# A change to a kernel

A Trainium2 kernel in Tile for eight cores. Each change is traced through the code before it is run; then its result is given, and at the end why.

## The inputs

From the reference program:

~~~python
D_MODEL = 1024
BATCH = 1
SEQ = 512
DEPTH = 2
N_MIXERS = 2
SB_HEADS = 16
SB_HEAD_DIM = D_MODEL // SB_HEADS
SB_BLOCK = 128
RET_HEADS = 4
RET_QK_DIM = D_MODEL // RET_HEADS
RET_V_DIM = 2 * D_MODEL // RET_HEADS
RET_CHUNK = 128
ROPE_BASE = 10000.0
MLP_HIDDEN = 4 * D_MODEL
RMS_EPS = 1e-6
GN_EPS = 1e-6
N_SB_LAYERS = (DEPTH + N_MIXERS - 1) // N_MIXERS
N_RET_LAYERS = DEPTH // N_MIXERS
kernel_name = "hybrid_stickbreaking_retention_trunk"
F32 = jnp.float32
_drawn_inputs = setup_float32
def setup_float32(seed: int = 0) -> dict:
    key = jax.random.key(0)
    ks = jax.random.split(key, 11)
    def w(k, shape, fan_in):
        return jax.random.normal(k, shape, F32) * (fan_in ** -0.5)
    def gain(k, shape):
        return 1.0 + 0.05 * jax.random.normal(k, shape, F32)
    return {
        "x": jax.random.normal(ks[0], (BATCH, SEQ, D_MODEL), F32),
        "w_sb_in": w(ks[1], (N_SB_LAYERS, D_MODEL, 3 * D_MODEL), D_MODEL),
        "w_sb_out": w(ks[2], (N_SB_LAYERS, D_MODEL, D_MODEL), D_MODEL),
        "w_ret_in": w(ks[3], (N_RET_LAYERS, D_MODEL, 6 * D_MODEL), D_MODEL),
        "w_ret_out": w(ks[4], (N_RET_LAYERS, 2 * D_MODEL, D_MODEL), 2 * D_MODEL),
        "g_mix": gain(ks[5], (DEPTH, D_MODEL)),
        "g_mlp": gain(ks[6], (DEPTH, D_MODEL)),
        "w_mlp_up": w(ks[7], (DEPTH, D_MODEL, MLP_HIDDEN), D_MODEL),
        "w_mlp_down": w(ks[8], (DEPTH, MLP_HIDDEN, D_MODEL), MLP_HIDDEN),
        "g_final": gain(ks[9], (D_MODEL,)),
    }
def setup_float32(seed=0):
    import zlib
    import numpy as np
    out = dict(_drawn_inputs(seed))
    spreads = {}
    factors = {}
    for name, (base, spread) in spreads.items():
        noise = np.random.default_rng([zlib.crc32(name.encode()), seed]).standard_normal(out[name].shape)
        drawn = base * np.exp(spread * noise) if base else spread * noise
        out[name] = __import__('jax').numpy.asarray(drawn.astype(out[name].dtype))
    for name, factor in factors.items():
        out[name] = (out[name] * factor).astype(out[name].dtype)
    return out
def setup_inputs():
    return {k: jnp.asarray(v).astype(jnp.bfloat16) for k, v in setup_float32(0).items()}
~~~

## The kernel

This version passes the check below.

~~~python
import ml_dtypes
import numpy as np
from concourse import bass, mybir
from concourse.replica_groups import get_cc_xor_peer_info
BF = mybir.dt.bfloat16
F16 = mybir.dt.float16
F32 = mybir.dt.float32
ACT = mybir.ActivationFunctionType
ALU = mybir.AluOpType
G8 = [list(range(8))]
NG, TG, TO = 2, 256, 32
LAST = ((0, 16), (16, 16))
EPS = 1e-6
def input_shard_spec():
    mesh = ("core_a", "core_b", "hbm")
    return {"w_mlp_up": (None, None, mesh), "w_mlp_down": (None, mesh, None)}
def _tables():
    inv = 1.0 / (10000.0 ** np.linspace(0.0, 1.0, 128))
    per = np.zeros((8, 128, 768 + 512), np.float64)
    for c in range(8):
        h, s = c // 2, c % 2
        lg = np.log1p(-(2.0 ** (-5.0 - h)))
        tok = [np.array([64 * i + 32 * (s ^ w) + j for i in range(4) for j in range(32)]) for w in range(2)]
        at = 0
        for g in range(NG):
            for j in range(2 * g + 2):
                key = tok[j % 2] + TG * (j // 2)
                rel = (tok[0] + TG * g)[None, :] - key[:, None]
                per[c, :, at : at + 128] = np.where(rel >= 0, np.exp(lg * np.maximum(rel, 0)) / 16.0, 0.0)
                at += 128
        for g in range(NG):
            a = (tok[0] + TG * g)[None, :] * inv[:, None]
            per[c, :, 768 + 256 * g : 768 + 256 * g + 128] = np.cos(a)
            per[c, :, 768 + 256 * g + 128 : 768 + 256 * g + 256] = np.sin(a)
    sel = np.zeros((8, 128, 2, TO))
    for c in range(8):
        sel[c, 32 * (c % 4) + np.arange(TO), c // 4, np.arange(TO)] = 1.0
    return per.reshape(1024, 1280).astype(ml_dtypes.bfloat16), sel.reshape(1024, 2 * TO).astype(ml_dtypes.bfloat16)
def kernel(tc, ins, outs):
    nc = tc.nc
    per_d, sel_d = [nc.inline_tensor(a, name=n) for a, n in zip(_tables(), ("t_per", "t_sel"))]
    x, out = ins["x"][0], outs[0][0]
    pid = nc.partition_id()
    par = pid % 2
    head = pid // 2
    def dep(a, b):
        tc.add_manual_dep(a.ins, b.ins.name, mybir.DependencyInfo(mybir.DependencyClass.Sync, mybir.DependencyReason.DATA), reason="pace")
    with tc.sbuf_pool(name="cst", bufs=1) as cp, tc.sbuf_pool(name="wts", bufs=1) as wp, tc.sbuf_pool(name="act", bufs=1) as ap, tc.sbuf_pool(name="tmp", bufs=2) as tp, tc.psum_pool(name="ps", bufs=8) as pp, tc.manual_schedule():
        def ps(shape, dt=F32):
            return pp.tile(shape, dt, name="bank", tag="bank")
        xt = [ap.tile([128, 1024], BF, name=f"x{b}") for b in range(4)]
        cb = cp.tile([128, 384], BF, name="cb")
        ch = cp.tile([128, 256], F16, name="ch")
        onesf = cp.tile([128, 128], F32, name="onesf")
        per = cp.tile([128, 1280], BF, name="per")
        grow = cp.tile([16, 128], BF, name="grow")
        grow2 = cp.tile([24, 128], BF, name="grow2")
        sel = cp.tile([128, 2 * TO], BF, name="sel")
        zero = cp.tile([128, 512], BF, name="zero")
        ident, negmask, onesb = cb[:, 0:128], cb[:, 128:256], cb[:, 256:384]
        tri, nones = ch[:, 0:128], ch[:, 128:256]
        wqkv = wp.tile([128, 3, 8, 128], BF, name="wqkv")
        def load_qkv(i):
            nc.sync.dma_start(out=wqkv[:, i], in_=ins["w_sb_in"][0, :, bass.ds(pid * 128 + 1024 * i, 128)].rearrange("(k p) n -> p k n", p=128))
        nc.vector.memset(zero[:], 0.0)
        nc.vector.memset(onesf[:], 1.0)
        nc.vector.memset(onesb, 1.0)
        nc.vector.memset(nones, -1.0)
        nc.gpsimd.memset(cb[:, 0:256], 0.0)
        nc.gpsimd.affine_select(out=ident, in_=ident, compare_op=ALU.not_equal, fill=1.0, base=0, pattern=[[-1, 128]], channel_multiplier=1)
        nc.sync.dma_start(out=xt[0][:], in_=x[0:128, :])
        nc.sync.dma_start(out=grow[:], in_=ins["g_mix"].rearrange("l (k p) -> (l k) p", p=128))
        nc.scalar.dma_start(out=xt[1][:], in_=x[128:256, :])
        nc.scalar.preload_act_table_set("natural_log_exp_and_others")
        nc.gpsimd.affine_select(out=negmask, in_=negmask, compare_op=ALU.is_gt, fill=-1e30, base=0, pattern=[[1, 128]], channel_multiplier=-1)
        nc.gpsimd.memset(tri, -1.0)
        nc.gpsimd.affine_select(out=tri, in_=tri, compare_op=ALU.is_ge, fill=0.0, base=0, pattern=[[-1, 128]], channel_multiplier=1)
        nc.gpsimd.dma_start(out=grow2[0:16, :], in_=ins["g_mlp"].rearrange("l (k p) -> (l k) p", p=128))
        nc.gpsimd.dma_start(out=grow2[16:24, :], in_=ins["g_final"].rearrange("(k p) -> k p", p=128))
        load_qkv(0)
        load_qkv(1)
        for b in range(2, 4):
            nc.sync.dma_start(out=xt[b][:], in_=x[128 * b : 128 * b + 128, :])
        load_qkv(2)
        nc.sync.dma_start(out=sel[:], in_=sel_d[bass.ds(pid * 128, 128), :])
        chain, gates = [], []
        def paced(dst, src):
            d = nc.sync.dma_start(out=dst, in_=src)
            if len(chain) >= 4:
                dep(d, chain[-4])
            if gates:
                dep(d, gates.pop())
            chain.append(d)
        def chunks(dst, src, ktiles, cols):
            v = src.rearrange("(k p) n -> p k n", p=128)
            n = max(1, 1024 // cols)
            for i in range(0, ktiles, n):
                yield paced(dst[:, i : i + n], v[:, i : i + n])
        def wload(name, src, ktiles, cols):
            t = wp.tile([128, ktiles, cols], BF, name=name, tag=name.rstrip("01"))
            for _ in chunks(t, src, ktiles, cols):
                pass
            return t
        wo = wload("wo", ins["w_sb_out"][0], 8, 1024)
        wup, wdn = [None, None], [None, None]
        wup[0] = wload("wup0", ins["w_mlp_up"][0], 8, 512)
        hbuf = [[ap.tile([128, 8, 8, TO], BF, name=f"hall{l}{g}") for g in range(NG)] for l in range(2)]
        hbuf.append(hbuf[0])
        fin = hbuf[1]
        oall = [ap.tile([128, 8, TO], BF, name=f"oall{g}") for g in range(NG)]
        yall = [ap.tile([128, 4, 2, 4, TO], BF, name=f"yall{g}") for g in range(NG)]
        rcv = [[[ap.tile([128, 8, 4, TO], BF, name=f"rcv{g}{p}") for p in range(2)] for g in range(NG)]] * 2
        kvo = [ap.tile([128, 768], BF, name=f"kvo{g}") for g in range(NG)]
        kvp = [ap.tile([128, 768], BF, name=f"kvp{g}") for g in range(NG)]
        ysend = [ap.tile([128, 4, 2, 4, TO], BF, name=f"ysend{g}") for g in range(NG)]
        fall = [t for l in hbuf[:2] for t in l] + oall + yall + kvp + [t for g in rcv[0] for t in g]
        with tc.collective(replica_groups=G8, shared_outs=[t[:] for t in fall], sems=26) as cc:
            sems = list(cc.sems)
            def bcast(dst, src, **kw):
                s = sems.pop(0)
                inc = cc.remote_dma_broadcast_einops(dst, src, remote_sem=s, **kw)
                cc.wait_inc(s, inc, acquire=[dst])
            gt = cp.tile([128, 40], F32, name="gt")
            def load_gains(src, lo, n):
                gps = ps([128, n], BF)
                nc.tensor.transpose(gps[:], src[:], ident[0:n, 0:n])
                nc.vector.tensor_copy(gt[:, lo : lo + n], gps[:])
            eps = cp.tile([128, 1], F32, name="eps")
            nc.vector.memset(eps[:], EPS)
            def rsqrt(dst, src, scale):
                nc.scalar.activation(dst, src, ACT.Ln, scale=scale, bias=eps[:])
                nc.scalar.activation(dst, dst, ACT.Exp, scale=-0.5)
            def gcol(i):
                return gt[:, 8 * i : 8 * i + 8].unsqueeze(2)
            xT = [ap.tile([128, 8, TG], BF, name=f"xT{g}") for g in range(NG)]
            rsB = [ap.tile([128, TG], F32, name=f"rsB{g}") for g in range(NG)]
            rsc = [ap.tile([128, 2], F32, name=f"rsc{g}") for g in range(2)]
            h = [None, None]
            st = {}
            def load_x(b):
                st["t", b] = [ps([128, 4, 128], BF) for _ in range(2)]
                for k in range(8):
                    nc.tensor.matmul(st["t", b][k // 4][:, k % 4], lhsT=xt[b][:, 128 * k : 128 * k + 128], rhs=ident, is_transpose=True, start=k % 4 == 0, stop=k % 4 == 3)
            def evac_x(b, i, eng, ks=range(4)):
                g, o, t = b // 2, 128 * (b % 2), st["t", b][i]
                if eng is nc.vector:
                    nc.vector.tensor_tensor(xT[g][:, 4 * i : 4 * i + 4, o : o + 128], t[:], gcol(0)[:, 4 * i : 4 * i + 4].to_broadcast([128, 4, 128]), ALU.mult)
                else:
                    for k in ks:
                        nc.scalar.activation(xT[g][:, 4 * i + k, o : o + 128], t[:, k], ACT.Copy, scale=gt[:, 4 * i + k : 4 * i + k + 1])
            def warm(n):
                p = ps([128, 512])
                for i in range(n):
                    nc.tensor.matmul(p[:], lhsT=zero[:, 0:128], rhs=zero[:], start=i == 0, stop=i == n - 1)
            def stats_x(b, eng):
                g = b // 2
                if b % 2 == 0:
                    st["ss", g] = tp.tile([128, 2], F32, name="ss")
                ss = st["ss", g][:, b % 2 : b % 2 + 1]
                junk = tp.tile([128, 1024], BF, name="junk", tag="t2k", bufs=10)
                if eng is nc.scalar:
                    nc.scalar.activation(junk[:], xt[b][:], ACT.Square, accum_out=ss)
                else:
                    eng.tensor_tensor_reduce(junk[:], xt[b][:], xt[b][:], 1.0, 0.0, ALU.mult, ALU.add, ss)
            def stats_r(g):
                rsqrt(rsc[g][:], st["ss", g][:], 1.0 / 1024)
            def stats_d(g):
                for b in range(2):
                    dg = tp.tile([128, 128], F32, name="dg")
                    nc.vector.tensor_scalar(dg[:], ident, rsc[g][:, b : b + 1], None, ALU.mult)
                    st["dg", g, b] = dg
            def spread_x(g):
                rp = ps([128, 2, 128])
                for b in range(2):
                    nc.tensor.matmul(rp[:, b], lhsT=onesf[:], rhs=st["dg", g, b][:], start=b == 0, stop=b == 1)
                nc.scalar.activation(rsB[g][:], rp[:].rearrange("p b n -> p (b n)"), ACT.Copy)
            def proj_qk(g, i):
                if i == 0:
                    st["qk", g] = ps([128, 2, TG])
                p = st["qk", g]
                for k in range(8):
                    nc.tensor.matmul(p[:, i], lhsT=wqkv[:, i, k], rhs=xT[g][:, k], start=k == 0 and i == 0, stop=k == 7 and i == 1)
            def evac_qk(g):
                p = st["qk", g]
                qT = ap.tile([128, TG], BF, name=f"qT{g}")
                kT = ap.tile([128, TG], BF, name=f"kT{g}")
                nc.vector.scalar_tensor_tensor(qT[:], p[:, 0], 0.125, rsB[g][:], ALU.mult, ALU.mult)
                nc.vector.tensor_tensor(kT[:], p[:, 1], rsB[g][:], ALU.mult)
                st["q", g], st["k", g] = qT, kT
            def proj_v(g, b):
                if b == 0:
                    st["pv", g] = ps([128, 2, 128])
                pv = st["pv", g]
                if True:
                    for k in range(8):
                        nc.tensor.matmul(pv[:, b], lhsT=xT[g][:, k, 128 * b : 128 * b + 128], rhs=wqkv[:, 2, k], start=k == 0 and b == 0, stop=k == 7 and b == 1)
            def evac_v(g):
                pv = st["pv", g]
                v = ap.tile([128, 2, 128], BF, name=f"v{g}")
                for b in range(2):
                    nc.vector.tensor_scalar(v[:, b], pv[:, b], rsc[g][:, b : b + 1], None, ALU.mult)
                st["v", g] = v
            def att_blocks(g):
                nj = 2 * g + 2
                return [(j, j // 2, TG * (j % 2), 128 if j == nj - 1 else 0, 128 if j == nj - 1 else TG) for j in range(nj)]
            def att_z(g):
                masks = []
                for b in reversed(range(g + 1)):
                    mine = [e for e in att_blocks(g) if e[1] == b]
                    for hh in range(2):
                        st["z", g, hh, b] = ps([128, 512])
                    for j, _, c, lo, w in mine:
                        for hh in range(2):
                            hp = slice(64 * hh, 64 * hh + 64)
                            z = st["z", g, hh, b]
                            last = j == mine[-1][0]
                            diag = j >= 2 * g
                            nc.tensor.matmul(z[:, c : c + w], lhsT=st["k", j // 2][hp, 128 * (j % 2) : 128 * (j % 2) + 128], rhs=st["q", g][hp, lo:TG], start=j == mine[0][0], stop=last and not diag)
                            if diag:
                                masks.append((z[:, c : c + 128], last))
                for dst, last in masks:
                    nc.tensor.matmul(dst, lhsT=ident, rhs=negmask, start=False, stop=last)
            def bank_width(key):
                return sum(e[4] for e in att_blocks(key[0]) if e[1] == key[2])
            def att_e(*key):
                w = bank_width(key)
                ab = tp.tile([128, 512], F32, name="ab", tag="t2k", bufs=10)
                nc.scalar.activation(ab[:, 0:w], st["z", *key][:, 0:w], ACT.Exp)
                nc.vector.tensor_scalar(ab[:, 0:w], ab[:, 0:w], 2.0**60, None, ALU.min)
                st["ab", *key] = ab
            def att_l(*key):
                w = bank_width(key)
                ab = st["ab", *key]
                nc.scalar.activation(ab[:, 0:w], ab[:, 0:w], ACT.Ln, bias=1.0)
                sp = tp.tile([128, 512], F16, name="sp", bufs=4)
                nc.vector.tensor_tensor(sp[:, 0:w], st["z", *key][:, 0:w], ab[:, 0:w], ALU.max)
                st["sp", *key] = sp
            def att_c(g, hh):
                for b in reversed(range(g + 1)):
                    z = st["z", g, hh, b]
                    mine = [e for e in att_blocks(g) if e[1] == b]
                    w_all = sum(e[4] for e in mine)
                    todo = []
                    for j, _, c, lo, w in mine:
                        for j2, b2, c2, lo2, w2 in att_blocks(g):
                            if j2 >= j:
                                todo.append((z[:, c + lo2 - lo : c + w], tri if j2 == j else nones, st["sp", g, hh, b2][:, c2 : c2 + w2]))
                    for i, (o_, l_, r_) in enumerate(todo):
                        nc.tensor.matmul(o_, lhsT=l_, rhs=r_, start=False, stop=i == len(todo) - 1, skip_group_check=True)
                    a = tp.tile([128, 512], BF, name="a", bufs=4)
                    nc.scalar.activation(a[:, 0:w_all], z[:, 0:w_all], ACT.Exp)
                    st["a", g, hh, b] = a
            def att_o(g, hh):
                hp = slice(64 * hh, 64 * hh + 64)
                if hh == 0:
                    st["po", g] = ps([128, TG])
                nj = 2 * g + 2
                for n, (j, b, c, lo, w) in enumerate(att_blocks(g)):
                    nc.tensor.matmul(st["po", g][hp, lo:TG], lhsT=st["v", j // 2][:, j % 2, hp], rhs=st["a", g, hh, b][:, c : c + w], start=n == 0, stop=n == nj - 1)
            def att_send(g):
                ot = ap.tile([128, TG], BF, name=f"ot{g}")
                st["ot!", g] = nc.vector.tensor_copy(ot[:], st["po", g][:])
                bcast(oall[g][:], ot[:], rearrange="R p (S c) -> S p R c")
            def att_res(g):
                p = ps([128, 8, TO])
                st["res", g] = p
                for f in range(8):
                    for t in range(2):
                        nc.tensor.matmul(p[:, f], lhsT=xt[2 * g + t][:, 128 * f : 128 * f + 128], rhs=sel[:, TO * t : TO * t + TO], start=f == 0 and t == 0, stop=False)
            def att_out(g):
                p = st["res", g]
                for k in range(8):
                    for f in range(8):
                        mm = nc.tensor.matmul(p[:, f], lhsT=wo[:, k, 128 * f : 128 * f + 128], rhs=oall[g][:, k], start=False, stop=f == 7 and k == 7)
                        st.setdefault(("out", g), mm)
            def keep_h(g):
                h[g] = ap.tile([128, 8, TO], F32, name=f"h1{g}")
                nc.vector.tensor_copy(h[g][:], st["res", g][:])
            def norm_a(g, src, gi):
                sq = tp.tile([128, 8, TO], BF, name="sq")
                nc.scalar.activation(sq[:], src, ACT.Square)
                hg = tp.tile([128, 8, TO], F32, name="hg")
                nc.vector.tensor_tensor(hg[:], src, gcol(gi).to_broadcast([128, 8, TO]), ALU.mult)
                st["nrm", g] = sq, hg, gi
            def norm_b(g, dst):
                sq, hg, gi = st["nrm", g]
                sm = ps([128, TO])
                for k in range(8):
                    nc.tensor.matmul(sm[:], lhsT=onesb, rhs=sq[:, k], start=k == 0, stop=k == 7)
                r = tp.tile([128, TO], F32, name="r")
                rsqrt(r[:], sm[:], 1.0 / 1024)
                hn = tp.tile([128, 8, TO], BF, name="hn")
                st["hn!", g] = nc.vector.tensor_tensor(hn[:], hg[:], r[:].unsqueeze(1).to_broadcast([128, 8, TO]), ALU.mult)
                bcast(dst[:], hn[:], repeat="R p k c -> S p k R c" if gi in (1, 4) else "R p k c -> S p R k c")
            def mlp_up(l, g, t):
                mlp_mm(l, g, t)
                mlp_relu(l, g, t)
            def mlp_mm(l, g, t):
                src = hbuf[2 * l][g]
                p = ps([128, 2, TG])
                st["up", g, t] = p
                for i in range(2):
                    for k in range(8):
                        c = 128 * (2 * t + i)
                        mm = nc.tensor.matmul(p[:, i], lhsT=wup[l][:, k, c : c + 128], rhs=src[:, :, k, :], start=k == 0 and i == 0, stop=k == 7 and i == 1)
                        st.setdefault(("up!", l, g), mm)
            def mlp_relu(l, g, t):
                if t == 0:
                    st["u", g] = tp.tile([128, 4, TG], BF, name="u", tag="t2k", bufs=10)
                r = tp.tile([128, 2, TG], BF, name="relu")
                for i in ((0, 1), (1, 2)) if t else ((0, 2),):
                    nc.scalar.activation(r[:, i[0] : i[1]], st["up", g, t][:, i[0] : i[1]], ACT.Relu)
                    nc.vector.tensor_tensor(st["u", g][:, 2 * t + i[0] : 2 * t + i[1]], r[:, i[0] : i[1]], r[:, i[0] : i[1]], ALU.mult)
            def mlp_down(l, g, piece, t, eng=None):
                u = st["u", g]
                if t == 0:
                    st["part"] = tp.tile([128, 8, 4, TO], BF, name="part", tag="t2k", bufs=10)
                part = st["part"]
                p = ps([128, 2, TG])
                for k in range(4):
                    for i in range(2):
                        c = 128 * (4 * piece + 2 * t + i)
                        st["down", l, g, piece, t] = nc.tensor.matmul(p[:, i], lhsT=wdn[l][:, k, c : c + 128], rhs=u[:, k], start=k == 0 and i == 0, stop=k == 3 and i == 1)
                dst = part[:, :, 2 * t : 2 * t + 2, :].rearrange("p s f c -> p f s c")
                srcp = p[:].rearrange("p f (s c) -> p f s c", c=TO)
                if t == 0 or eng is nc.vector:
                    st["part!"] = nc.vector.tensor_copy(dst, srcp)
                else:
                    st["part!"] = nc.scalar.activation(dst, srcp, ACT.Copy)
                if t == 1:
                    bcast(rcv[l][g][piece][:], part[:], rearrange="R p (S) f c -> S p (R) f c")
            def last_down(l, g, n, t):
                lo, w = LAST[n]
                u = st["u", g][:].rearrange("p k (s c) -> p k s c", c=TO)
                if t == 0:
                    st["part"] = tp.tile([128, 8, 8, w], BF, name="part", tag="t2k", bufs=10)
                part = st["part"]
                p = ps([128, 4, 8 * w])
                for k in range(4):
                    for i in range(4):
                        c = 128 * (4 * t + i)
                        nc.tensor.matmul(p[:, i], lhsT=wdn[l][:, k, c : c + 128], rhs=u[:, k, :, lo : lo + w], start=k == 0 and i == 0, stop=k == 3 and i == 3)
                dst = part[:, :, 4 * t : 4 * t + 4, :].rearrange("p s f c -> p f s c")
                srcp = p[:].rearrange("p f (s c) -> p f s c", c=w)
                if t == 0:
                    nc.vector.tensor_copy(dst, srcp)
                else:
                    nc.scalar.activation(dst, srcp, ACT.Copy)
                    bcast(last_rcv(l, g, n), part[:], rearrange="R p (S) f c -> S p (R) f c")
            def last_rcv(l, g, n):
                lo, w = LAST[n]
                flat = rcv[l][g][lo // 16][:].rearrange("p r f c -> p (r f c)")
                at = 64 * (lo % 16)
                return flat[:, at : at + 64 * w].rearrange("p (r f c) -> p r f c", r=8, c=w)
            def last_reduce(l, g, n):
                lo, w = LAST[n]
                p = ps([128, 8, w])
                src = last_rcv(l, g, n)
                for r in range(8):
                    nc.tensor.matmul(p[:].rearrange("p f c -> p (f c)"), lhsT=ident, rhs=src[:, r].rearrange("p f c -> p (f c)"), start=r == 0, stop=r == 7)
                hn = tp.tile([128, 8, w], F32, name=f"hlast{w}")
                nc.vector.tensor_tensor(hn[:], p[:], h[g][:, :, lo : lo + w], ALU.add)
                sq = tp.tile([128, 8, w], BF, name=f"sql{w}")
                nc.scalar.activation(sq[:], hn[:], ACT.Square)
                hg = tp.tile([128, 8, w], F32, name=f"hgl{w}")
                nc.vector.tensor_tensor(hg[:], hn[:], gcol(4).to_broadcast([128, 8, w]), ALU.mult)
                st["last", n] = sq, hg
            def last_norm(g, n):
                lo, w = LAST[n]
                sq, hg = st["last", n]
                sm = ps([128, w])
                for k in range(8):
                    nc.tensor.matmul(sm[:], lhsT=onesb, rhs=sq[:, k], start=k == 0, stop=k == 7)
                r = tp.tile([128, w], F32, name=f"rl{w}")
                rsqrt(r[:], sm[:], 1.0 / 1024)
                hn = tp.tile([128, 8, w], BF, name=f"hnl{w}")
                nc.vector.tensor_tensor(hn[:], hg[:], r[:].unsqueeze(1).to_broadcast([128, 8, w]), ALU.mult)
                bcast(last_fin(n), hn[:], repeat="R p k c -> S p k R c")
            def last_fin(n):
                lo, w = LAST[n]
                return fin[1][:].rearrange("p a b c -> p (a b c)")[:, 64 * lo : 64 * (lo + w)].rearrange("p (k r c) -> p k r c", k=8, c=w)
            def last_store(g, n):
                lo, w = LAST[n]
                yo = tp.tile([8 * w, 1024], BF, name="yo", tag="t2k", bufs=10)
                src = last_fin(n)
                dst = out[TG * g : TG * g + TG, :].rearrange("(r c) d -> r c d", c=TO)[:, lo : lo + w, :]
                for i in (1, 0):
                    p = ps([8 * w, 4, 128], BF)
                    for k in range(4):
                        nc.tensor.matmul(p[:, k], lhsT=src[:, 4 * i + k].rearrange("p r c -> p (r c)"), rhs=ident, is_transpose=True, start=k == 0, stop=k == 3)
                    pf = p[:].rearrange("p k c -> p (k c)")
                    if i == 0:
                        nc.vector.tensor_copy(yo[:, 0:512], pf)
                        nc.sync.dma_start(out=dst[:, :, 0:512], in_=yo[:, 0:512])
                    else:
                        nc.scalar.activation(yo[:, 512:1024], pf, ACT.Copy)
                        nc.scalar.dma_start(out=dst[:, :, 512:1024], in_=yo[:, 512:1024])
            def reduce(l, g, piece, on_pe=False):
                if piece == 0:
                    st["hn", g] = ap.tile([128, 8, TO], F32, name=f"h{2 * l + 2}{g}")
                hn = st["hn", g]
                f = slice(4 * piece, 4 * piece + 4)
                src = rcv[l][g][piece][:].rearrange("p r f c -> p (f c) r")
                if on_pe:
                    p = ps([128, 4, TO])
                    for r in range(8):
                        nc.tensor.matmul(p[:], lhsT=ident, rhs=rcv[l][g][piece][:, r], start=r == 0, stop=r == 7)
                    nc.vector.tensor_tensor(hn[:, f], p[:], h[g][:, f], ALU.add)
                else:
                    sm = tp.tile([128, 4 * TO], F32, name="rsum")
                    nc.vector.tensor_reduce(sm[:], src, mybir.AxisListType.X, ALU.add)
                    nc.vector.tensor_tensor(hn[:, f], sm[:].rearrange("p (f c) -> p f c", c=TO), h[g][:, f], ALU.add)
                if piece == 1:
                    h[g] = hn
            def ret_own(g):
                own = tp.tile([128, 8, 4, TO], BF, name="own", tag="t2k", bufs=10)
                nc.vector.tensor_copy(own[:], hbuf[1][g][:].rearrange("p k (i s) c -> p k i s c", s=2)[:, :, :, bass.ds(par, 1)].squeeze(3))
                st["own", g] = own
            def ret_kq(g, i, t):
                if i == 0 and t == 0:
                    st["kq", g] = ps([128, 2, 2, 128])
                p = st["kq", g]
                for k in range(8):
                    st["kq", g, i, t] = nc.tensor.matmul(p[:, i, t], lhsT=wr[1 - i][:, k, 128 * t : 128 * t + 128], rhs=st["own", g][:, k], start=k == 0 and i == 0 and t == 0, stop=k == 7 and i == 1 and t == 1)
            def ret_rot(g):
                p = st["kq", g][:].rearrange("p i t n -> p (i t) n")
                c = 768 + 256 * g
                t1 = tp.tile([128, 4, 128], F32, name="t1", tag="t2k", bufs=10)
                t2 = tp.tile([128, 4, 128], F32, name="t2", tag="t2k", bufs=10)
                nc.vector.tensor_tensor(t1[:], p, per[:, c : c + 128].unsqueeze(1).to_broadcast([128, 4, 128]), ALU.mult)
                nc.vector.tensor_tensor(t2[:], p, per[:, c + 128 : c + 256].unsqueeze(1).to_broadcast([128, 4, 128]), ALU.mult)
                st["rot", g] = t1, t2
            def ret_rot2(g):
                t1, t2 = st["rot", g]
                qt = ap.tile([128, 2, 128], BF, name=f"qt{g}")
                st["qt", g] = qt
                kt = kvo[g][:, 0:256].rearrange("p (t n) -> p t n", t=2)
                for i, dst in enumerate((kt, qt[:])):
                    eng = nc.gpsimd if i else nc.vector
                    eng.tensor_tensor(dst[:, 0], t1[:, 2 * i], t2[:, 2 * i + 1], ALU.subtract)
                    eng.tensor_tensor(dst[:, 1], t1[:, 2 * i + 1], t2[:, 2 * i], ALU.add)
            def ret_v(g):
                p = ps([128, 512])
                for k in range(8):
                    nc.tensor.matmul(p[:], lhsT=st["own", g][:, k].rearrange("p i c -> p (i c)"), rhs=wr[2][:, k, :], start=k == 0, stop=k == 7)
                nc.scalar.activation(kvo[g][:, 256:768], p[:], ACT.Copy)
            def ret_x(g):
                s = sems.pop(0)
                incs = set()
                for arm in tc.SwitchCoreId([mybir.EngineType.Pool]):
                    peer = get_cc_xor_peer_info(arm.logical, 1, node_id_4=arm.node_id_4)
                    cc.remote_dma(kvp[g][:], kvo[g][:], remote_sem=s, pid=peer.peer_pid, routing_id=peer.peer_routing_id, dma_engine_mask=peer.peer_dma_mask)
                    incs.add(bin(peer.peer_dma_mask).count("1"))
                assert len(incs) == 1
                cc.wait_inc(s, incs.pop(), acquire=[kvp[g][:]])
            def kv(j):
                t = (kvo, kvp)[j % 2][j // 2]
                return t[:, 0:256].rearrange("p (t n) -> p t n", t=2), t[:, 256:768]
            def center_w(k):
                m = tp.tile([128, 1], F32, name="wm")
                junk = tp.tile([128, 512], BF, name="junkv")
                nc.scalar.activation(junk[:], wr[2][:, k], ACT.Copy, scale=1.0 / 512, accum_out=m[:])
                nc.vector.tensor_scalar(wr[2][:, k], wr[2][:, k], m[:], None, ALU.subtract)
            def ret_gm(g, half):
                own = st["own", g]
                if half == 0:
                    st["pg", g] = ps([128, 4, 128])
                for i in range(2 * half, 2 * half + 2):
                    for k in range(8):
                        nc.tensor.matmul(st["pg", g][:, i], lhsT=wr[3][:, k, 128 * i : 128 * i + 128], rhs=own[:, k], start=k == 0 and i == 0, stop=k == 7 and i == 3)
            def ret_gc(g):
                pg = st["pg", g]
                eg = tp.tile([128, 4, 128], F32, name="eg", tag="t2k", bufs=10)
                nc.scalar.activation(eg[:], pg[:], ACT.Exp, scale=-1.0)
                nc.vector.tensor_scalar(eg[:], eg[:], 2.0**60, None, ALU.min)
                nc.scalar.activation(eg[:], eg[:], ACT.Ln, bias=1.0)
                st["eg", g] = eg
            def ret_gd(g):
                pg, eg = st["pg", g], st["eg", g]
                sg = ap.tile([128, 4, 128], BF, name=f"sg{g}")
                nc.scalar.activation(eg[:], eg[:], ACT.Exp, scale=-1.0)
                nc.vector.tensor_tensor(sg[:], pg[:], eg[:], ALU.mult)
                st["sg", g] = sg
            def ret_og(g):
                og = tp.tile([128, 4, 128], F32, name="og", tag="t2k", bufs=10)
                nc.vector.tensor_tensor(og[:], st["o", g][:], st["sg", g][:], ALU.mult)
                st["og", g] = og
            def ret_s(g, late):
                nj = 2 * g + 2
                if not late:
                    st["s", g] = ps([128, 512])
                    st["sT", g] = tp.tile([128, 512], BF, name="sT")
                s, sT = st["s", g], st["sT", g]
                js = range(nj - 1, nj) if late else range(nj - 1)
                for j in js:
                    for dk in range(2):
                        nc.tensor.matmul(s[:, 128 * j : 128 * j + 128], lhsT=kv(j)[0][:, dk], rhs=st["qt", g][:, dk], start=j == 0 and dk == 0, stop=dk == 1 and j == js[-1], skip_group_check=True)
                lo, hi = 128 * js[0], 128 * js[-1] + 128
                nc.vector.tensor_tensor(sT[:, lo:hi], s[:, lo:hi], per[:, 256 * g + lo : 256 * g + hi], ALU.mult)
            def ret_o(g):
                nj = 2 * g + 2
                sT = st["sT", g]
                o = ps([128, 4, 128])
                for j in range(nj):
                    for e in range(4):
                        nc.tensor.matmul(o[:, e], lhsT=kv(j)[1][:, 128 * e : 128 * e + 128], rhs=sT[:, 128 * j : 128 * j + 128], start=e == 0 and j == 0, stop=e == 3 and j == nj - 1)
                sq = tp.tile([128, 4, 128], BF, name="sqo")
                nc.scalar.activation(sq[:], o[:], ACT.Square)
                st["o", g], st["sqo", g] = o, sq
            def ret_var(g):
                sq = st["sqo", g]
                sm = ps([128, 128])
                for e in range(4):
                    nc.tensor.matmul(sm[:], lhsT=onesb, rhs=sq[:, e], start=e == 0, stop=e == 3)
                r = tp.tile([128, 128], F32, name="ro")
                rsqrt(r[:], sm[:], 1.0 / 512)
                st["ro", g] = r
            def ret_send(g):
                og, r = st["og", g], st["ro", g]
                dst = ysend[g][:, :, bass.ds(par, 1)].squeeze(2)
                nc.vector.tensor_tensor(dst, og[:].rearrange("p e (i c) -> p i e c", c=TO), r[:].rearrange("p (i c) -> p i c", c=TO).unsqueeze(2).to_broadcast([128, 4, 4, TO]), ALU.mult)
                bcast(yall[g][:].rearrange("p i s e c -> p (i s) e c"), ysend[g][:].rearrange("p i s e c -> p (i s) e c"), rearrange="R p (S) e c -> S p (R) e c")
            def ret_ysel(g):
                y = tp.tile([128, 4, 4, TO], BF, name="ysel")
                nc.vector.tensor_copy(y[:], yall[g][:, :, bass.ds(par, 1)].squeeze(2))
                st["y", g] = y
            def ret_out(g):
                y = st["y", g]
                p = ps([128, 8, TO])
                for f in range(8):
                    for k in range(16):
                        if f == 1:
                            st.setdefault(("rout1", g), st["rout", g])
                        st["rout", g] = nc.tensor.matmul(p[:, f], lhsT=wro[k // 8][:, k % 8, 128 * f : 128 * f + 128], rhs=y[:, k // 4, k % 4], start=f == 0 and k == 0, stop=f == 7 and k == 15)
                hn = ap.tile([128, 8, TO], F32, name=f"h3{g}")
                nc.vector.tensor_tensor(hn[:], p[:], h[g][:], ALU.add)
                h[g] = hn
            def store(g, b):
                yo = tp.tile([128, 1024], BF, name="yo", tag="t2k", bufs=10)
                for i in range(2):
                    p = ps([128, 4, 128], BF)
                    for k in range(4):
                        nc.tensor.matmul(p[:, k], lhsT=fin[g][:, 4 * i + k, 4 * b : 4 * b + 4, :], rhs=ident, is_transpose=True, start=k == 0, stop=k == 3)
                    pf = p[:].rearrange("p k c -> p (k c)")
                    if i == 0:
                        nc.vector.tensor_copy(yo[:, 0:512], pf)
                    else:
                        nc.scalar.activation(yo[:, 512:1024], pf, ACT.Copy)
                t0 = TG * g + 128 * b
                nc.sync.dma_start(out=out[t0 : t0 + 128, :], in_=yo[:])
            wr = [wp.tile([128, 8, n], BF, name=f"wr{i}") for i, n in enumerate((256, 256, 512, 512))]
            wro = []
            def later_weights():
                wdn[0] = wp.tile([128, 4, 1024], BF, name="wdn0", tag="wdn")
                yield from chunks(wdn[0], ins["w_mlp_down"][0], 4, 1024)
                for i, n in ((2, 512), (1, 256), (0, 256), (3, 512)):
                    base = (0, 1024, 2048, 4096)[i]
                    yield from chunks(wr[i], ins["w_ret_in"][0, :, bass.ds(head * n + base, n)], 8, n)
                    if i == 2:
                        yield paced(per[:], per_d[bass.ds(pid * 128, 128), :])
                for i, tag in enumerate(("wro", "wo")):
                    wro.append(wp.tile([128, 8, 1024], BF, name=f"wro{i}", tag=tag))
                    yield from chunks(wro[i], ins["w_ret_out"][0, 1024 * i : 1024 * i + 1024], 8, 1024)
                wup[1] = wp.tile([128, 8, 512], BF, name="wup1", tag="wup")
                yield from chunks(wup[1], ins["w_mlp_up"][1], 8, 512)
                wdn[1] = wp.tile([128, 4, 1024], BF, name="wdn1", tag="wdn")
                yield from chunks(wdn[1], ins["w_mlp_down"][1], 4, 1024)
            stream = later_weights()
            def feed(n, after):
                gates.extend([after] * min(n, 4))
                for _ in range(n):
                    next(stream)
                gates.clear()
            A, B = 0, 1
            stats_x(0, nc.scalar)
            stats_x(1, nc.scalar)
            warm(5)
            load_x(0)
            load_gains(grow, 0, 16)
            load_x(1)
            stats_r(A)
            for i in range(4):
                evac_x(i // 2, i % 2, nc.vector)
            for g in range(NG):
                nc.gpsimd.memset(ysend[g][:], 0.0)
            stats_d(A)
            warm(3)
            proj_qk(A, 0)
            spread_x(A)
            proj_qk(A, 1)
            evac_qk(A)
            stats_x(2, nc.scalar)
            load_x(2)
            load_x(3)
            att_z(A)
            evac_x(2, 0, nc.vector)
            evac_x(2, 1, nc.vector)
            evac_x(3, 1, nc.scalar, (0, 1))
            att_e(A, 0, 0)
            att_e(A, 1, 0)
            att_res(A)
            proj_v(A, 0)
            proj_v(A, 1)
            att_l(A, 0, 0)
            att_l(A, 1, 0)
            evac_v(A)
            evac_x(3, 1, nc.scalar, (2, 3))
            warm(1)
            att_c(A, 0)
            att_c(A, 1)
            stats_x(3, nc.scalar)
            evac_x(3, 0, nc.vector)
            att_o(A, 0)
            att_o(A, 1)
            att_send(A)
            proj_qk(B, 0)
            stats_r(B)
            stats_d(B)
            proj_qk(B, 1)
            spread_x(B)
            evac_qk(B)
            load_gains(grow2, 16, 24)
            att_out(A)
            norm_a(A, st["res", A][:], 2)
            proj_v(B, 0)
            norm_b(A, hbuf[0][A])
            feed(12, st["hn!", A])
            att_z(B)
            att_e(B, 0, 1)
            att_e(B, 0, 0)
            proj_v(B, 1)
            evac_v(B)
            keep_h(A)
            att_l(B, 0, 1)
            att_l(B, 0, 0)
            att_e(B, 1, 1)
            att_e(B, 1, 0)
            warm(3)
            att_l(B, 1, 1)
            att_l(B, 1, 0)
            mlp_mm(0, A, 0)
            att_c(B, 0)
            att_c(B, 1)
            mlp_relu(0, A, 0)
            att_res(B)
            mlp_up(0, A, 1)
            att_o(B, 0)
            att_o(B, 1)
            att_send(B)
            feed(4, st["ot!", B])
            for k in range(4):
                center_w(k)
            mlp_down(0, A, 0, 0)
            att_out(B)
            norm_a(B, st["res", B][:], 2)
            mlp_down(0, A, 0, 1, nc.vector)
            norm_b(B, hbuf[0][B])
            keep_h(B)
            center_w(4)
            mlp_down(0, A, 1, 0)
            center_w(5)
            mlp_down(0, A, 1, 1)
            feed(8, st["part!"])
            reduce(0, A, 0)
            center_w(6)
            center_w(7)
            warm(4)
            reduce(0, A, 1)
            mlp_mm(0, B, 0)
            mlp_relu(0, B, 0)
            norm_a(A, h[A][:], 1)
            mlp_up(0, B, 1)
            norm_b(A, hbuf[1][A])
            feed(1, st["hn!", A])
            mlp_down(0, B, 0, 0)
            mlp_down(0, B, 0, 1)
            mlp_down(0, B, 1, 0)
            mlp_down(0, B, 1, 1)
            feed(5, st["part!"])
            ret_own(A)
            reduce(0, B, 0)
            ret_kq(A, 0, 0)
            ret_kq(A, 0, 1)
            ret_kq(A, 1, 0)
            ret_kq(A, 1, 1)
            reduce(0, B, 1, on_pe=True)
            norm_a(B, h[B][:], 1)
            ret_gm(A, 0)
            ret_rot(A)
            norm_b(B, hbuf[1][B])
            ret_rot2(A)
            ret_gm(A, 1)
            ret_gc(A)
            ret_v(A)
            ret_x(A)
            ret_s(A, False)
            ret_own(B)
            ret_gd(A)
            ret_kq(B, 0, 0)
            ret_kq(B, 0, 1)
            feed(4, st["kq", B, 0, 0])
            ret_s(A, True)
            ret_kq(B, 1, 0)
            ret_o(A)
            ret_kq(B, 1, 1)
            ret_og(A)
            ret_var(A)
            ret_send(A)
            ret_rot(B)
            ret_rot2(B)
            ret_v(B)
            ret_x(B)
            ret_ysel(A)
            ret_gm(B, 0)
            ret_out(A)
            norm_a(A, h[A][:], 3)
            feed(5, st["rout1", A])
            ret_s(B, False)
            ret_s(B, True)
            warm(1)
            norm_b(A, hbuf[2][A])
            ret_gm(B, 1)
            ret_o(B)
            ret_gc(B)
            warm(2)
            ret_var(B)
            ret_gd(B)
            ret_og(B)
            ret_send(B)
            warm(2)
            mlp_up(1, A, 0)
            feed(2, st["up!", 1, A])
            mlp_up(1, A, 1)
            ret_ysel(B)
            mlp_down(1, A, 0, 0)
            ret_out(B)
            norm_a(B, h[B][:], 3)
            mlp_down(1, A, 0, 1, nc.vector)
            norm_b(B, hbuf[2][B])
            mlp_down(1, A, 1, 0)
            mlp_down(1, A, 1, 1)
            reduce(1, A, 0)
            reduce(1, A, 1)
            mlp_mm(1, B, 0)
            mlp_relu(1, B, 0)
            norm_a(A, h[A][:], 4)
            mlp_up(1, B, 1)
            norm_b(A, fin[A])
            last_down(1, B, 0, 0)
            last_down(1, B, 0, 1)
            last_down(1, B, 1, 0)
            last_down(1, B, 1, 1)
            store(A, 0)
            last_reduce(1, B, 0)
            warm(1)
            last_norm(B, 0)
            warm(1)
            last_reduce(1, B, 1)
            warm(2)
            last_norm(B, 1)
            store(A, 1)
            last_store(B, 0)
            warm(3)
            last_store(B, 1)
~~~

## The check

Each version is built for the chip and then run in the instruction-level simulator with its race detector on. The run must end, and the outputs must be finite and agree with the reference within bounds. A version can fail by a data race, a semaphore race, a deadlock, NaN or inf, wrong values, a read of memory that it has not written, or a refusal by the build. The simulator fills memory that was never written with NaN and refuses most reads of bytes that still belong to an earlier tile. Tile gives a tile its slot at its first write; tiles of one tag take their slots in the order in which the code first writes them, while other ready work may be reordered; a deadlock over slots is found when the kernel is built. The race detector takes semaphore waits and drains, with what follows from them, as order. Queue order serves between TensorE's matmuls and transposes, except in the row-tile case below; on another engine it does not order a compute instruction's write after an earlier compute instruction's read, whatever the distance. It also counts as data races, when nothing orders them, two engines on one PSUM bank and 32-partition quadrant, reads included; two matmuls from different row tiles of one tiling mode into one bank and quadrant; and two Pool instructions in which different Q7 cores both read or both write the same 16 partitions, the cores being counted from each operand's start partition. A wait on an engine's compute instruction covers its earlier compute instructions. Most reads of SBUF or PSUM bytes last written under another tensor's name are refused, padding included.

## Change 1, to the kernel above

~~~diff
--- before.py
+++ after.py
@@ -103,7 +103,6 @@
             return t
         wo = wload("wo", ins["w_sb_out"][0], 8, 1024)
         wup, wdn = [None, None], [None, None]
-        wup[0] = wload("wup0", ins["w_mlp_up"][0], 8, 512)
         hbuf = [[ap.tile([128, 8, 8, TO], BF, name=f"hall{l}{g}") for g in range(NG)] for l in range(2)]
         hbuf.append(hbuf[0])
         fin = hbuf[1]
@@ -295,11 +294,12 @@
             def mlp_up(l, g, t):
                 mlp_mm(l, g, t)
                 mlp_relu(l, g, t)
-            def mlp_mm(l, g, t):
+            def mlp_mm(l, g, t, half=None):
                 src = hbuf[2 * l][g]
-                p = ps([128, 2, TG])
-                st["up", g, t] = p
-                for i in range(2):
+                if half != 1:
+                    st["up", g, t] = ps([128, 2, TG])
+                p = st["up", g, t]
+                for i in (0, 1) if half is None else (half,):
                     for k in range(8):
                         c = 128 * (2 * t + i)
                         mm = nc.tensor.matmul(p[:, i], lhsT=wup[l][:, k, c : c + 128], rhs=src[:, :, k, :], start=k == 0 and i == 0, stop=k == 7 and i == 1)
@@ -551,6 +551,8 @@
             wr = [wp.tile([128, 8, n], BF, name=f"wr{i}") for i, n in enumerate((256, 256, 512, 512))]
             wro = []
             def later_weights():
+                wup[0] = wp.tile([128, 8, 512], BF, name="wup0", tag="wup")
+                yield from chunks(wup[0], ins["w_mlp_up"][0], 8, 512)
                 wdn[0] = wp.tile([128, 4, 1024], BF, name="wdn0", tag="wdn")
                 yield from chunks(wdn[0], ins["w_mlp_down"][0], 4, 1024)
                 for i, n in ((2, 512), (1, 256), (0, 256), (3, 512)):
@@ -572,15 +574,17 @@
                     next(stream)
                 gates.clear()
             A, B = 0, 1
-            stats_x(0, nc.scalar)
-            stats_x(1, nc.scalar)
             warm(5)
             load_x(0)
             load_gains(grow, 0, 16)
             load_x(1)
+            stats_x(0, nc.vector)
+            stats_x(1, nc.scalar)
             stats_r(A)
-            for i in range(4):
-                evac_x(i // 2, i % 2, nc.vector)
+            evac_x(0, 0, nc.vector)
+            evac_x(0, 1, nc.vector)
+            evac_x(1, 0, nc.vector)
+            evac_x(1, 1, nc.scalar)
             for g in range(NG):
                 nc.gpsimd.memset(ysend[g][:], 0.0)
             stats_d(A)
@@ -613,18 +617,19 @@
             att_o(A, 0)
             att_o(A, 1)
             att_send(A)
+            feed(4, st["ot!", A])
             proj_qk(B, 0)
             stats_r(B)
             stats_d(B)
+            load_gains(grow2, 16, 24)
             proj_qk(B, 1)
+            att_out(A)
             spread_x(B)
+            norm_a(A, st["res", A][:], 2)
             evac_qk(B)
-            load_gains(grow2, 16, 24)
-            att_out(A)
-            norm_a(A, st["res", A][:], 2)
             proj_v(B, 0)
             norm_b(A, hbuf[0][A])
-            feed(12, st["hn!", A])
+            feed(8, st["hn!", A])
             att_z(B)
             att_e(B, 0, 1)
             att_e(B, 0, 0)
@@ -635,7 +640,7 @@
             att_l(B, 0, 0)
             att_e(B, 1, 1)
             att_e(B, 1, 0)
-            warm(3)
+            warm(4)
             att_l(B, 1, 1)
             att_l(B, 1, 0)
             mlp_mm(0, A, 0)
@@ -643,19 +648,23 @@
             att_c(B, 1)
             mlp_relu(0, A, 0)
             att_res(B)
-            mlp_up(0, A, 1)
+            mlp_mm(0, A, 1, 0)
             att_o(B, 0)
             att_o(B, 1)
+            mlp_mm(0, A, 1, 1)
             att_send(B)
-            feed(4, st["ot!", B])
-            for k in range(4):
+            feed(6, st["ot!", B])
+            mlp_relu(0, A, 1)
+            for k in range(2):
                 center_w(k)
-            mlp_down(0, A, 0, 0)
             att_out(B)
             norm_a(B, st["res", B][:], 2)
+            mlp_down(0, A, 0, 0)
+            norm_b(B, hbuf[0][B])
             mlp_down(0, A, 0, 1, nc.vector)
-            norm_b(B, hbuf[0][B])
             keep_h(B)
+            center_w(2)
+            center_w(3)
             center_w(4)
             mlp_down(0, A, 1, 0)
             center_w(5)
@@ -671,7 +680,7 @@
             norm_a(A, h[A][:], 1)
             mlp_up(0, B, 1)
             norm_b(A, hbuf[1][A])
-            feed(1, st["hn!", A])
+            feed(2, st["hn!", A])
             mlp_down(0, B, 0, 0)
             mlp_down(0, B, 0, 1)
             mlp_down(0, B, 1, 0)
@@ -729,7 +738,7 @@
             ret_send(B)
             warm(2)
             mlp_up(1, A, 0)
-            feed(2, st["up!", 1, A])
+            feed(3, st["up!", 1, A])
             mlp_up(1, A, 1)
             ret_ysel(B)
             mlp_down(1, A, 0, 0)
~~~

### Trace

1. Hunks in order.
 - wup0's up-front load goes.
 - `mlp_mm` gains `half`: with `half == 1` it reuses `st["up", g, t]` instead of taking a bank.
 - `later_weights` now creates wup0 (tag "wup") and yields its chunks first.
 - Prologue: `stats_x(0)` moves to VectorE, both stats go after `load_x(1)`, and `evac_x(1, 1)` moves to ScalarE.
 - Middle of A/B: a new `feed(4, st["ot!", A])`, `load_gains(grow2, 16, 24)` and `att_out(A)` earlier, `norm_a` before `evac_qk(B)`, feed 12 becomes 8.
 - warm 3 becomes 4.
 - `mlp_up(0, A, 1)` is split into two halves around `att_o`, with its relu after the send.
 - feed 4 becomes 6, `center_w` is spread out, `norm_b(B, hbuf[0][B])` precedes `mlp_down(0, A, 0, 1)`.
 - feed 1 becomes 2, and feed 2 becomes 3.

2. Does the stream end exactly? `n = max(1, 1024 // cols)` gives wup0 8/2 = 4, wdn0 4, wr2 4, per 1, wr1 2, wr0 2, wr3 4, wro0 8, wro1 8, wup1 4, wdn1 4, which is 45. The feeds are 4+8+6+8+2+5+4+5+3 = 45. No `StopIteration` arises.

3. Is each weight written before its first read in the code? Cumulative counts:
 - At 4, wup0 is whole, ahead of `mlp_mm(0, A, 0)`.
 - At 12, wdn0 and wr2 are whole, ahead of `center_w(0)` and `mlp_down(0, A, 0, 0)`.
 - At 18, per, wr1, wr0 and wr3's first chunk are issued. `ret_kq` and `ret_rot` come later.
 - At 26, wr3 is whole and wro0 has 5 chunks. `ret_gm(A, 0)` is later.
 - At 28 wro0 has 7. At 33 wro0 has 8 and wro1 has 4. At 37 wro1 has 8, ahead of `ret_out(A)`.
 - At 42, wup1 is whole and wdn1 has 1, ahead of `mlp_up(1, A, 0)`.
 - At 45, wdn1 is whole, ahead of `mlp_down(1, A, 0, 0)`.
 Every read follows its writes, and Tile's tracking supplies the waits.

4. Can the single-slot weight tags lock up? wro1 (tag "wo") is first written at item 30, in `feed(5, st["part!"])`, after `att_out(B)`, the last reader of wo. wup1 is first written at item 38, after `mlp_up(0, B, 1)`. wdn1 is first written at item 42, after `mlp_down(0, B, 1, 1)`. Each release depends only on earlier code.
 The new gate is the VectorE copy to `ot` in `att_send(A)`. What does that copy need from the sync queue? Only x, qkv and the other early loads, issued before the gated DMA. No cycle. `chain` now begins with wo's 8 entries, so `chain[-4]` exists for every gated item.

5. The split bank. `mlp_mm(0, A, 1, 0)` takes a bank, and i = 0, k = 0 has start. Its stop condition `k == 7 and i == 1` is not met. Then `att_o(B, ·)` writes the po bank, and `mlp_mm(0, A, 1, 1)` fetches the same tile and writes columns 256 to 511 with start False throughout, stopping at k = 7. Could the second half add to stale sums? The Trainium skill's PSUM page says the first flagged matmul clears the bits of the whole 2 KiB bank, so k = 0 of i = 1 overwrites. No other tile owns that bank meanwhile, because `mlp_relu(0, A, 1)` still has to read it. With `half=None` the loop is (0, 1) and a bank is taken, as the other calls expect.

6. Eight banks: count the live ones at each new first write. The prologue reaches warm, four x banks and gps: 6 at most. After `att_send(A)` only res A is live. `proj_qk(B, 0)` makes 2, gps 3, rp 3, then `evac_qk` leaves res. pv makes 2, the norm's sm 3, and `att_z(B)` adds 4 to res and pv: 6. `keep_h(A)` and `evac_v(B)` leave the four z banks; warm and up0 bring at most 6. After `att_c` and relu: res B, up1 and po make 3. Then res B, the down bank and sm make 3. All are under 8, and each holder's last reader stands earlier than any write that would need its slot.

7. `stats_x(0, nc.vector)` takes a branch that no call in the passing version takes: `eng.tensor_tensor_reduce(junk[:], xt[b][:], xt[b][:], 1.0, 0.0, ALU.mult, ALU.add, ss)`. Are the operands legal? Both inputs are the same bf16 SBUF tile, so start quadrants agree. Junk is bf16, and the accumulator column is F32, so the sum is kept in fp32. Scale 1 and seed 0 give the sum of squares, like the Square with `accum_out`. The signature is not printed; the argument list reads as a complete one. This stays a residual build risk.
 `ss` is created at b = 0, still called first. VectorE writes column 0, ScalarE column 1: disjoint bytes. `stats_r` on ScalarE reads both, and Tile adds the wait on VectorE.

8. `evac_x(1, 1, nc.scalar)` runs four Copies from its own bank into xT[A][:, 4..7, 128:256], with F32 gain columns as scale. VectorE reads other tiles, hence other banks. On ScalarE it sits after `stats_r(A)`, which waits on VectorE's reduce; that waits on nothing of ScalarE. No loop.

9. `norm_a(A, ..., 2)` reads gt columns 16 to 23. `load_gains(grow2, 16, 24)` writes 16 to 39 and is still earlier. PE order is `proj_qk(B, 1)`, `att_out(A)`, `spread_x(B)`. VectorE meets hg before `evac_qk(B)`; hg needs `att_out(A)`, which needs every core's `att_send(A)`, issued earlier on each. `spread_x` needs dg, queued on VectorE before hg. No core waits on a peer's later send.

10. Broadcast order: hn for hbuf[0][B] now goes before part for rcv[0][A][0]. Both pop a semaphore in the same order on every core, and the number of pops is unchanged. `st["part"]` survives from t = 0 to t = 1, since `norm_b` does not touch it. Can the later overwrite of hbuf[0] through hbuf[2] meet a remote reader? Sending hn for hbuf[2] follows receipt of every core's part and y, which follow that core's `mlp_mm(0, ·)` reads. The chain stays closed.

11. `mlp_relu(0, A, 1)` fills u slices 2 and 3 before `mlp_down(0, A, 0, 0)`. `center_w` runs for 0,1 then 2,3,4, 5, 6,7: all eight once, before `ret_v(A)`. The two-slot tags sq, hg and hn keep their allocation order.

12. Weighing: counts, slots, banks and cross-core order all close. The riskiest new access is the VectorE reduce into `ss`, closed by the F32 tile and by the tracked read in `stats_r`; only its unseen builder signature is left. The split accumulation closes on the bank-wide clear. The forecast is that the version will pass.

Verdict before the run: it passes the check (chance of passing: 88 in 100).

### Result

The version passed the check.

## Why change 1 passed

A near version read memory that it had not written, or went out of bounds:

~~~text
concourse.bass_interp.WorkerFailure: Worker process crashed during simulation: 1 (exit code 1), 2 (exit code 1), 3 (exit code 1), 4 (exit code 1), 5 (exit code 1), 6 (exit code 1), 7 (exit code 1), 8 (exit code 1)
Worker 1 raised RuntimeError: Attempt to read data for sbuf tensor gt_186 (id: 38) accessed memory that's uninitialized
(The other workers' errors are in this exception's `raised`, and on stderr.)
~~~

From that version to this one:

~~~diff
--- before.py
+++ after.py
@@ -622,4 +622,5 @@
             stats_r(B)
             stats_d(B)
+            load_gains(grow2, 16, 24)
             proj_qk(B, 1)
             att_out(A)
@@ -628,5 +629,4 @@
             evac_qk(B)
             proj_v(B, 0)
-            load_gains(grow2, 16, 24)
             norm_b(A, hbuf[0][A])
             feed(8, st["hn!", A])
@@ -739,5 +739,5 @@
             warm(2)
             mlp_up(1, A, 0)
-            feed(2, st["up!", 1, A])
+            feed(3, st["up!", 1, A])
             mlp_up(1, A, 1)
             ret_ysel(B)
~~~

The easiest place to break was the gain table. `norm_a(A, st["res", A][:], 2)` multiplies by `gcol(2)`, columns 16 to 23 of `gt`. Only `load_gains(grow2, 16, 24)` writes them, as columns 16 to 39. The change moves `norm_a` ahead of `evac_qk(B)`, so the load must stand earlier still. It now follows `stats_d(B)`, before `proj_qk(B, 1)`, `att_out(A)` and `norm_a`, so the VectorE multiply comes after the copy into `gt` and takes its dependency from it.

The near version had the load after `proj_v(B, 0)`, hence after `norm_a`. The earlier `load_gains(grow, 0, 16)` had filled only columns 0 to 15. In code order the read then had no earlier writer to depend on, and no semaphore could be generated for one. The run stopped with "sbuf tensor gt_186" and "accessed memory that's uninitialized". The message names the tensor, not the reading instruction, but the `hg` multiply of that `norm_a` is the only read of `gt` that stood ahead of its writer there. The other differing line is a separate fault, which the message does not name: with `feed(2, st["up!", 1, A])` only 44 of the 45 chunks are issued, so the last chunk of `wdn1` would never be loaded.

In the kernel before the change, `load_gains(grow2, 16, 24)` stood directly before `att_out(A)` and `norm_a`, which gave the same order. The deciding rule comes from the code order together with the checker's refusal of never-written bytes, which the message shows. The simulator pass settles nothing about the chip.

The trace in hindsight. The forecast was right. Step 9 decided it: `norm_a` "reads gt columns 16 to 23", `load_gains(grow2, 16, 24)` writes 16 to 39 "and is still earlier". The near version breaks exactly that order. The recount holds: 45 chunks against 4+8+6+8+2+5+4+5+3 = 45, and cumulative counts 4, 12, 18, 26, 28, 33, 37, 42, 45. Step 7 left the signature of `tensor_tensor_reduce` open; the pass settles that the build accepts it. Step 12 ranked that call as riskiest, while the near run shows the gain load was the more exposed place.

To carry over. When a consumer such as `norm_a` is moved earlier in a Tile kernel, find which call writes the exact columns it reads and check that this call still precedes it in the code, because a read placed before its only writer gets no wait.
